# A change to a kernel

A Trainium2 kernel in Tile for eight cores. Each change is traced through the code before it is run; then its result is given, and at the end why.

## The inputs

From the reference program:

~~~python
D_MODEL = 2048
BATCH = 1
SEQ = 256
DEPTH = 1
GLA_HEADS = 4
GLA_DK = D_MODEL // 16
GLA_DV = D_MODEL // 8
GLA_GATE_RANK = 16
GLA_GATE_TAU = 16.0
GLA_CHUNK = 64
CONV_WIDTH = 4
NSA_HEADS = 8
NSA_KV_HEADS = 2
NSA_GROUP = NSA_HEADS // NSA_KV_HEADS
NSA_HEAD_DIM = 128
CMP_BLOCK = 32
CMP_STRIDE = 16
CMP_HIDDEN = 128
SEL_BLOCK = 64
SEL_TOPK = 16
WINDOW = 512
Q_BLOCK = 128
D_FF = -(-8 * D_MODEL // (3 * 256)) * 256
EPS = 1e-6
NEG = -1e30
GLA_QK = GLA_HEADS * GLA_DK
GLA_VW = GLA_HEADS * GLA_DV
GLA_QKV = 2 * GLA_QK + GLA_VW
NSA_QW = NSA_HEADS * NSA_HEAD_DIM
NSA_KVW = NSA_KV_HEADS * NSA_HEAD_DIM
MIX_WIDTH = GLA_VW + NSA_QW
PROJ_SIZES = (GLA_QKV, GLA_GATE_RANK, GLA_VW, NSA_QW, NSA_KVW, NSA_KVW, NSA_KVW, NSA_KVW, NSA_KVW, NSA_KVW, 3 * NSA_HEADS)
PROJ_WIDTH = sum(PROJ_SIZES)
kernel_name = 'hybrid_gla_nsa_block'
_drawn_inputs = setup_float32
def setup_float32(seed: int = 0) -> dict:
    key = jax.random.key(0)
    ks = jax.random.split(key, 22)
    def dense(k, shape, fan_in):
        return jax.random.normal(k, shape, jnp.float32) * fan_in ** -0.5
    def gain(k, d):
        return 1.0 + 0.02 * jax.random.normal(k, (DEPTH, d), jnp.float32)
    dh = NSA_HEAD_DIM
    return {
        'x': jax.random.normal(ks[0], (BATCH, SEQ, D_MODEL), jnp.float32),
        'attn_norm_g': gain(ks[1], D_MODEL),
        'w_in': dense(ks[2], (DEPTH, D_MODEL, PROJ_WIDTH), D_MODEL),
        'gla_conv_w': dense(ks[3], (DEPTH, CONV_WIDTH, GLA_QKV), CONV_WIDTH),
        'gla_gate_w2': dense(ks[4], (DEPTH, GLA_GATE_RANK, GLA_QK), GLA_GATE_RANK),
        'gla_gate_b': 0.02 * jax.random.normal(ks[5], (DEPTH, GLA_QK), jnp.float32),
        'gla_norm_g': gain(ks[6], GLA_DV),
        'nsa_q_norm_g': gain(ks[7], dh),
        'nsa_kc_norm_g': gain(ks[8], dh),
        'nsa_ks_norm_g': gain(ks[9], dh),
        'nsa_kw_norm_g': gain(ks[10], dh),
        'cmp_k_pos': 0.1 * jax.random.normal(ks[11], (DEPTH, CMP_BLOCK, dh), jnp.float32),
        'cmp_k_w1': dense(ks[12], (DEPTH, CMP_BLOCK * dh, CMP_HIDDEN), CMP_BLOCK * dh),
        'cmp_k_w2': dense(ks[13], (DEPTH, CMP_HIDDEN, dh), CMP_HIDDEN),
        'cmp_v_pos': 0.1 * jax.random.normal(ks[14], (DEPTH, CMP_BLOCK, dh), jnp.float32),
        'cmp_v_w1': dense(ks[15], (DEPTH, CMP_BLOCK * dh, CMP_HIDDEN), CMP_BLOCK * dh),
        'cmp_v_w2': dense(ks[16], (DEPTH, CMP_HIDDEN, dh), CMP_HIDDEN),
        'w_out': dense(ks[17], (DEPTH, MIX_WIDTH, D_MODEL), MIX_WIDTH),
        'ffn_norm_g': gain(ks[18], D_MODEL),
        'w_gate': dense(ks[19], (DEPTH, D_MODEL, D_FF), D_MODEL),
        'w_up': dense(ks[20], (DEPTH, D_MODEL, D_FF), D_MODEL),
        'w_down': dense(ks[21], (DEPTH, D_FF, D_MODEL), D_FF),
    }
def setup_float32(seed=0):
    import zlib
    import numpy as np
    out = dict(_drawn_inputs(seed))
    spreads = {}
    factors = {'attn_norm_g': 4.508,
     'gla_gate_w2': 4.034,
     'gla_gate_b': 187.674,
     'gla_norm_g': 6.426,
     'nsa_q_norm_g': 8.0,
     'nsa_kc_norm_g': 200.0,
     'nsa_ks_norm_g': 8.0,
     'nsa_kw_norm_g': 8.0,
     'cmp_k_pos': 8.0,
     'ffn_norm_g': 13.061,
     'cmp_v_pos': 8.0}
    for name, (base, spread) in spreads.items():
        noise = np.random.default_rng([zlib.crc32(name.encode()), seed]).standard_normal(out[name].shape)
        drawn = base * np.exp(spread * noise) if base else spread * noise
        out[name] = __import__('jax').numpy.asarray(drawn.astype(out[name].dtype))
    for name, factor in factors.items():
        out[name] = (out[name] * factor).astype(out[name].dtype)
    return out
def setup_inputs():
    return {k: jnp.asarray(v).astype(jnp.bfloat16) for k, v in setup_float32(0).items()}
~~~

## The kernel

This version passes the check below. Parts that the changes do not touch are left out, as marked.

~~~python
import concourse.bass as bass
from concourse import mybir
from concourse.masks import make_identity
F32 = mybir.dt.float32
F16 = mybir.dt.float16
BF = mybir.dt.bfloat16
A = mybir.ActivationFunctionType
OP = mybir.AluOpType
AX = mybir.AxisListType
ALL8 = ("core_a", "core_b", "hbm")
GROUPS = [list(range(8))]
EPS = 1e-6
NEG = -1e30
FF = 704
CHUNKS = ((0, 384), (384, 320))
def input_shard_spec():
    return {
        "w_out": (None, None, ALL8),
        "w_gate": (None, None, ALL8),
        "w_up": (None, None, ALL8),
        "w_down": (None, None, ALL8),
        "ffn_norm_g": (None, ALL8),
    }
def kernel(tc, ins, outs):
# ... lines 25 to 29 left out
    with (
        tc.tile_pool(name="sb", bufs=1) as sb,
        tc.tile_pool(name="wk", bufs=2) as wk,
# ... lines 33 to 35 left out
        tc.tile_pool(name="ps", bufs=8, space=bass.MemoryType.PSUM) as pp,
    ):
        ea = sb
        def bank(shape, dtype=F32, name="bk"):
            return pp.tile(shape, dtype, name=name, tag="bk")
        send_kv = sb.tile([128, 8, 256], F16, name="send_kv")
        recv_kv = sb.tile([128, 8, 256], F16, name="recv_kv")
        send_h = sb.tile([128, 30], F16, name="send_h")
        recv_h = sb.tile([128, 8, 30], F16, name="recv_h")
        send_d = sb.tile([128, 4], F32, name="send_d")
        recv_d = [sb.tile([128, 8, 4], F32, name=f"recv_d{i}") for i in range(5)]
        send_m = [sb.tile([128, 256], BF, name=f"send_m{i}") for i in range(2)]
        recv_m = [sb.tile([128, 8, 256], BF, name=f"recv_m{i}") for i in range(2)]
        send_g = [sb.tile([128, 128], F32, name=f"send_g{i}") for i in range(2)]
        recv_g = [sb.tile([128, 8, 128], F32, name=f"recv_g{i}") for i in range(2)]
        send_s = [sb.tile([128, 1], F32, name=f"send_s{i}") for i in range(2)]
        recv_s = [sb.tile([128, 8, 1], F32, name=f"recv_s{i}") for i in range(2)]
        send_f = [[sb.tile([128, 384], BF, name=f"send_f{i}{c}") for c in range(2)] for i in range(2)]
        recv_f = [[sb.tile([128, 8, 384], BF, name=f"recv_f{i}{c}") for c in range(2)] for i in range(2)]
        recv_n = [recv_f[i][0][:].rearrange("p r c -> p (r c)")[:, 0:2048].rearrange("p (r c) -> p r c", r=8) for i in range(2)]
        send_o = [sb.tile([128, 256], BF, name=f"send_o{i}") for i in range(2)]
        h32 = [sb.tile([128, 256], F32, name=f"h32{i}") for i in range(2)]
        rf = [sb.tile([128, 1], F32, name=f"rf{i}") for i in range(2)]
        rowT = sb.tile([128, 18], F32, name="rowT")
        wo = sb.tile([128, 16, 256], BF, name="wo")
        xm = sb.tile([128, 2, 256], BF, name="xm")
        wg = sb.tile([128, 16, FF], BF, name="wg")
        wu = sb.tile([128, 16, FF], BF, name="wu")
        id_bf = sb.tile([128, 128], BF, name="id_bf")
        id_f = sb.tile([128, 128], F32, name="id_f")
        ones_bf = sb.tile([128, 1], BF, name="ones_bf")
        hTs = [sb.tile([128, 2, 128], F32, name=f"hT{i}") for i in range(2)]
        sqhs = [sb.tile([128, 2, 128], BF, name=f"sqh{i}") for i in range(2)]
        mhalf = sb.tile([128, 4], F32, name="mhalf")
        recv_o = [wo[:].rearrange("p (i r) c -> p i r c", i=2)[:, i] for i in range(2)]
        recvs = [recv_kv, recv_h, *recv_d, *recv_m, *recv_g, *recv_s, *recv_f[0], *recv_f[1], wo]
        xt = ea.tile([128, 2, 2048], BF, name="xt")
# ... lines 73 to 75 left out
        rows = ea.tile([18, 128], BF, name="rows")
        nc.scalar.dma_start(out=rows[0:16, :], in_=ins["attn_norm_g"][0].rearrange("(k p) -> k p", p=128))
        nc.scalar.dma_start(out=rows[16:18, :], in_=ins["ffn_norm_g"][0].rearrange("(k p) -> k p", p=128))
        id_h = ea.tile([128, 128], F16, name="id_h")
        wz = ea.tile([128, 128], BF, name="wz")
        warm = ea.tile([128, 4], F32, name="warm")
        w = ea.tile([128, 16, 792], BF, name="w")
        wd = w[:].rearrange("p k n -> p (k n)")[:, 0:12288].rearrange("p (r m n) -> p r m n", r=8, m=6)
        nT = ea.tile([128, 16, 256], F16, name="nT")
        ssq = [ea.tile([128, 2], F32, name=f"ssq{i}") for i in range(2)]
        rstd = [ea.tile([128, 1], F32, name=f"rstd{i}") for i in range(2)]
        dg = [ea.tile([128, 128], F16, name=f"dg{i}") for i in range(2)]
# ... lines 88 to 91 left out
        SYNC = mybir.DependencyInfo(mybir.DependencyClass.Sync, mybir.DependencyReason.DATA)
        chain = []
        def track(d, *after):
            if len(chain) > 2:
                tc.add_manual_dep(d.ins, chain[-3].ins.name, SYNC, reason="bounded prefetch depth")
            for one in after:
                tc.add_manual_dep(d.ins, one.ins.name, SYNC, reason="the exchange goes first")
            chain.append(d)
        def load_ffn(c, qr, *after, which=(0, 1)):
            c0, n = CHUNKS[c]
            for dst, nm in [((wg, "w_gate"), (wu, "w_up"))[one] for one in which]:
                track(nc.sync.dma_start(
                    out=dst[:, qr * 4:qr * 4 + 4, c0:c0 + n],
                    in_=ins[nm][0][qr * 512:qr * 512 + 512, c0:c0 + n].rearrange("(k p) n -> p k n", p=128),
                ), *after)
        def load_part(c, k0, n_k, one, *after):
            c0, n = CHUNKS[c]
            dst, nm = ((wg, "w_gate"), (wu, "w_up"))[one]
            track(nc.sync.dma_start(
                out=dst[:, k0:k0 + n_k, c0:c0 + n],
                in_=ins[nm][0][k0 * 128:(k0 + n_k) * 128, c0:c0 + n].rearrange("(k p) n -> p k n", p=128),
            ), *after)
        def load_out(*after):
            track(nc.sync.dma_start(out=wo[:], in_=ins["w_out"][0].rearrange("(k p) n -> p k n", p=128)), *after)
            track(nc.sync.dma_start(out=xm[:], in_=x[:, bass.ds(pid * 256, 256)].rearrange("(i p) n -> p i n", p=128)))
        def keep_warm(n):
            pw = bank([128, 128])
            for _ in range(n):
                nc.tensor.matmul(pw[:], id_bf[:], id_bf[:], start=True, stop=True)
        def load_cols(dst0, n, src0):
            nc.sync.dma_start(
                out=w[:, :, dst0:dst0 + n],
                in_=w_in[:, src0].rearrange("(k p) n -> p k n", p=128),
            )
        def rsqrt_mean(dst, src, n):
            nc.vector.tensor_scalar(dst, src, 1.0 / n, EPS, OP.mult, OP.add)
            nc.gpsimd.tensor_tensor(dst, dst, mhalf[0:dst.shape[0], 0:dst.shape[1]], OP.pow)
        def prologue(warmups, early=None):
            nc.vector.memset(wz[:], 1.0)
            nc.vector.memset(mhalf[:], -0.5)
            nc.vector.memset(send_d[:], 0.0)
            nc.scalar.activation(warm[:], mhalf[:], A.Exp)
            make_identity(nc, id_bf[:])
            gather(s_d, recv_d[0], send_d)
            pw_ = bank([128, 128])
            for _ in range(warmups):
                nc.tensor.matmul(pw_[:], wz[:], wz[:], start=True, stop=True)
            nc.vector.memset(ones_bf[:], 1.0)
            for i in range(2):
                nc.vector.memset(send_f[i][1][64:128, 256:384], 0.0)
            if early is not None:
                early()
            nc.vector.tensor_copy(id_h[:], id_bf[:])
            pt = bank([128, 18], BF)
            nc.tensor.transpose(pt[:], rows[:], id_bf[0:18, 0:18])
            if warmups > 16:
                keep_warm(14)
            def square_sum(i, m):
                nc.scalar.activation(jka[:, 0:m], xt[:, i, 0:m], A.Square, scale=2048 ** -0.5, accum_out=ssq[i][:, 0:1])
                nc.vector.scalar_tensor_tensor(
                    jkb[:, 0:2048 - m], xt[:, i, m:2048], 1.0 / 2048, xt[:, i, m:2048], OP.mult, OP.mult,
                    accum_out=ssq[i][:, 1:2],
                )
            def inverse(i):
                nc.vector.scalar_tensor_tensor(rstd[i][:], ssq[i][:, 0:1], EPS, ssq[i][:, 1:2], OP.add, OP.add)
                nc.gpsimd.tensor_tensor(rstd[i][:], rstd[i][:], mhalf[:, 0:1], OP.pow)
# ... lines 158 to 162 left out
            nc.vector.tensor_copy(rowT[:], pt[:])
            nc.vector.tensor_copy(id_f[:], id_bf[:])
            for i in range(2):
                for kk in range(4):
                    pb = bank([128, 4, 128])
                    for a in range(4):
                        k = 4 * kk + a
                        nc.tensor.matmul(pb[:, a, :], xt[:, i, k * 128:(k + 1) * 128], dg[i][:], start=True, stop=True)
                    if kk % 2 == 0 or (i == 1 and kk == 3):
                        nc.vector.tensor_tensor(
# ... lines 173 to 178 left out
                        for a in range(4):
                            k = 4 * kk + a
                            nc.scalar.activation(nT[:, k, i * 128:(i + 1) * 128], pb[:, a, :], A.Copy, scale=rowT[:, k:k + 1])
        def proj_T(dst, c0, m):
            for k in range(16):
                nc.tensor.matmul(dst, w[:, k, c0:c0 + m], nT[:, k, :], start=k == 0, stop=k == 15)
        def proj(dst, i, c0, n):
            for k in range(16):
                nc.tensor.matmul(dst, nT[:, k, i * 128:(i + 1) * 128], w[:, k, c0:c0 + n], start=k == 0, stop=k == 15)
        with tc.collective(replica_groups=GROUPS, shared_outs=[r[:] for r in recvs], sems=17) as cc:
            s_d, s_kv, s_h, *s_all = cc.sems
            s_m, s_g, s_f, s_o, s_s, s_n = s_all[0:2], s_all[2:4], s_all[4:8], s_all[8:10], s_all[10:12], s_all[12:14]
            def gather(s, dst, src):
                dst, src = dst[:], src[:]
                n = cc.remote_dma_broadcast_einops(dst, src, remote_sem=s, repeat="R p f -> S p R f")
                cc.wait_inc(s, n, acquire=[dst])
            def send_on(s, dst, src):
                return cc.remote_dma_broadcast_einops(dst[:], src[:], remote_sem=s, repeat="R p f -> S p R f")
            def mixed_arrivals(i, n):
                cc.wait_inc(s_m[i], n, acquire=[recv_m[i][:], recv_d[3 + i][:]])
                cc.wait_inc(s_n[i], n, acquire=[recv_n[i][:], recv_d[3 + i][:]])
            def scatter(s, dst, src):
                dst, src = dst[:], src[:]
                n = cc.remote_dma_broadcast_einops(dst, src, remote_sem=s, rearrange="R P S F -> S P R F")
                cc.wait_inc(s, n, acquire=[dst])
            def nsa(kind):
                chain.clear()
                kv = "kv".index(kind)
                lo = 4 + 2 * kv
                j = nc.s_assert_within(pid, lo, lo + 1, skip_runtime_bounds_check_because="only cores lo and lo + 1 run this arm") - 4
                w1 = wg[:, :, 384:640]
                w2 = ea.tile([128, 128], BF, name="w2")
                rows3 = ea.tile([4, 128], BF, name="rows3")
                rowsp = ea.tile([16, 256], BF, name="rowsp")
                row3T = ea.tile([128, 4], F32, name="row3T")
                posT = ea.tile([128, 2, 16], F16, name="posT")
                qh = ea.tile([128, 2, 256], F16, name="qh")
                gate3 = ea.tile([128, 2, 6], F32, name="gate3")
                load_cols(0, 256, bass.ds(j * 256 + 4624, 256))
                load_cols(520, 128, bass.ds(j * 128 + 4112, 128))
                nc.sync.dma_start(out=rowsp[:], in_=ins[f"cmp_{kind}_pos"][0].rearrange("(g u) d -> g (u d)", u=2))
                for n, nm in enumerate(("nsa_q_norm_g", "nsa_kc_norm_g", "nsa_ks_norm_g", "nsa_kw_norm_g")):
                    nc.sync.dma_start(out=rows3[n:n + 1, :], in_=ins[nm][0:1, :])
                nc.sync.dma_start(out=w2[:], in_=ins[f"cmp_{kind}_w2"][0])
                load_cols(512, 6, bass.ds(j * 6 + 5648, 6))
                for half in range(2):
                    nc.sync.dma_start(
                        out=w[:, 8 * half:8 * half + 8, 256:512],
                        in_=w_in[1024 * half:1024 * half + 1024, bass.ds(j * 256 + 3088, 256)].rearrange("(k p) n -> p k n", p=128),
                    )
                nc.sync.dma_start(out=w1, in_=ins[f"cmp_{kind}_w1"][0].rearrange("(g p e) n -> p g (e n)", p=128, e=2))
                pw = ea.tile([128, 2, 2], F32, name="pw")
                perm = ea.tile([128, 2, 2, 128], F16, name="perm")
                def early():
                    nc.vector.memset(pw[:, 0, :], -0.5)
                    nc.vector.memset(pw[:, 1, :], 0.0)
                    nc.vector.memset(perm[:], 0.0)
                    nc.vector.memset(send_kv[:, 0:4, :], 0.0)
                prologue(32 if kv == 0 else 10, early)
                mcaus = ea.tile([128, 128], BF, name="mcaus")
# ... lines 239 to 242 left out
                mcmp = ea.tile([128, 2, 2, 15], BF, name="mcmp")
# ... lines 244 to 248 left out
                valid = ea.tile([128, 2], F32, name="valid")
# ... lines 250 to 256 left out
                gs = wk.tile([128, 3], F32, name="gs")
                rk = wk.tile([128, 2, 2], F32, name="rk")
                for i in range(2):
# ... lines 260 to 262 left out
                    if i == 1:
                        p3 = bank([128, 4], BF)
                        nc.tensor.transpose(p3[:], rows3[:], id_bf[0:4, 0:4])
                        ppos = bank([128, 2, 16], BF)
                        for e in range(2):
                            nc.tensor.transpose(ppos[:, e, :], rowsp[:, e::2], id_bf[0:16, 0:16])
                        nc.vector.tensor_copy(row3T[:], p3[:])
                        nc.vector.tensor_copy(posT[:], ppos[:])
                        nc.vector.tensor_scalar(gs[:], row3T[:, 1:4], row3T[:, 0:1], 128 ** -0.5, OP.mult, OP.mult)
                    for v in range(2):
                        kj = wk.tile([128, 128], F32, name="kj")
# ... lines 274 to 279 left out
                    )
                    kv_ready = nc.vector.tensor_tensor(
                        send_kv[:, 4:8, i * 128:(i + 1) * 128].rearrange("p (v two) d -> p v two d", two=2),
                        pk[:].rearrange("p (v d) -> p v d", v=2).unsqueeze(2).to_broadcast([128, 2, 2, 128]),
# ... lines 284 to 289 left out
                cT = ea.tile([128, 256], F16, name="cT")
# ... lines 291 to 293 left out
                ca = ea.tile([128, 2, 16, 15], F16, name="ca")
                def arrange():
                    pca = bank([128, 2, 256])
                    for e in range(2):
                        for u in range(2):
                            nc.tensor.matmul(pca[:, e, 0:255], perm[:, e, u, :], cT[:, u:u + 255], start=u == 0, stop=u == 1)
                    for e in range(2):
                        src = pca[:, e, :].rearrange("p (b g two) -> p g b two", g=8, two=2)[:, :, :, 0]
                        for half in range(2):
                            nc.vector.tensor_tensor(
                                ca[:, e, 8 * half:8 * half + 8, :], src[:, :, half:half + 15],
                                posT[:, e, 8 * half:8 * half + 8].unsqueeze(2).to_broadcast([128, 8, 15]), OP.add,
                            )
                ht = wk.tile([128, 15], F32, name="ht")
                hb = wk.tile([128, 15], F16, name="hb")
                zz = wk.tile([15, 128], F16, name="zz")
                dzz = wk.tile([15, 2, 15], F16, name="dzz")
                zj = wk.tile([15, 128], F32, name="zj")
                rc = wk.tile([15, 1], F32, name="rc")
                rq = [ea.tile([128, 2], F32, name=f"rq{i}") for i in range(2)]
                gt = wk.tile([128, 2, 6], F32, name="gt")
                qT = ea.tile([128, 2, 2, 128], F16, name="qT")
                kT = ea.tile([128, 2, 256], F16, name="kT")
                kvs = recv_kv[:, 4:8, :].rearrange("p s (i d) -> p s i d", i=2)
                pqs = [None, None]
                def gate_logits(i):
                    nc.scalar.activation(gt[:, i, :], pqs[i][:, 256:262], A.Tanh, scale=0.5)
                def turn_q(i, pqt):
                    for hh in range(2):
                        nc.tensor.transpose(pqt[:, hh, :], qh[:, i, hh * 128:(hh + 1) * 128], id_h[:])
                    nc.scalar.copy(qT[:, i], pqt[:])
# ... lines 325 to 329 left out
                for hh in range(2):
                    qj = wk.tile([128, 128], F32, name="qj")
# ... lines 332 to 340 left out
                )
                ph = bank([128, 15])
                pqt = [bank([128, 2, 128], F16) for _ in range(2)]
                pks = [bank([128, 256], F16) for _ in range(2)]
# ... lines 345 to 350 left out
                for hh in range(2):
                    qj = wk.tile([128, 128], F32, name="qj")
# ... lines 353 to 358 left out
                for n in range(32):
                    g, e = n // 2, n % 2
                    nc.tensor.matmul(ph[:], w1[:, g, e * 128:(e + 1) * 128], ca[:, e, g, :], start=n == 0, stop=n == 31)
                    if n == 19:
                        for a in range(2):
# ... lines 364 to 367 left out
                        for hh in range(2):
                            nc.tensor.transpose(pqt[1][:, hh, :], qh[:, 1, hh * 128:(hh + 1) * 128], id_h[:])
                nc.scalar.activation(ht[:], ph[:], A.Tanh, scale=0.5)
                nc.scalar.copy(qT[:, 1], pqt[1][:])
                nc.vector.scalar_tensor_tensor(hb[:], ht[:], 1.0, ph[:], OP.add, OP.mult)
                gate_logits(1)
                nc.gpsimd.tensor_scalar(gate3[:], gt[:], 0.5, 0.5, OP.mult, OP.add)
# ... lines 375 to 379 left out
                nms = [ea.tile([128, 2, 2], F32, name=f"nm{i}") for i in range(2)]
                sms = [ea.tile([128, 2, 2], F32, name=f"sm{i}") for i in range(2)]
                cfs = [ea.tile([128, 2, 2], F32, name=f"cf{i}") for i in range(2)]
                dcf = after_x[:, 0:1024].rearrange("p (u t) -> p u t", u=8)
                def top(i, hh):
                    nc.vector.tensor_reduce(nms[i][:, hh, :], pscs[i, hh][:], AX.X, OP.max, negate=True)
                    if i == 1:
                        nc.vector.tensor_tensor(
                            nms[1][:, hh, :], nms[1][:, hh, :], rq[1][:, hh:hh + 1].to_broadcast([128, 2]), OP.mult
                        )
                def exps(i, hh, parts=(0, 1)):
                    if parts[0] == 0:
                        prs[i, hh] = ea.tile([128, 2, 128 * (i + 1)], BF, name=f"pr{i}{hh}")
                    pr = prs[i, hh]
                    for a in parts:
                        nc.scalar.activation(
                            pr[:, a, :], pscs[i, hh][:, a, :], A.Exp, scale=rq[1][:, hh:hh + 1] if i == 1 else 1.0,
                            bias=nms[i][:, hh, a:a + 1], accum_out=sms[i][:, hh, a:a + 1],
                        )
                def scores(i, hh):
                    S = 128 * (i + 1)
                    ps_ = pscs[i, hh] = bank([128, 2, S])
                    for a in range(2):
                        nc.tensor.matmul(ps_[:, a, :], qT[:, i, hh, :], kT[:, a, 0:S], start=True, stop=False)
                        nc.tensor.matmul(ps_[:, a, S - 128:S], id_bf[:], mcaus[:], start=False, stop=True)
                def weights(i, done=False):
                    if not done:
                        nc.vector.reciprocal(cfs[i][:], sms[i][:])
                    nc.vector.tensor_tensor(
                        cfs[i][:], cfs[i][:], gate3[:, i, :].rearrange("p (h c) -> p h c", c=3)[:, :, 1:3], OP.mult
                    )
                def weigh(i, hh, on=nc.vector, parts=(0, 1)):
                    for a in parts:
                        on.tensor_scalar(dcf[:, 4 * i + 2 * hh + a, :], id_bf[:], cfs[i][:, hh, a:a + 1], None, OP.mult)
                poms = {}
                prTs = {}
                ppts = {}
                def spread(i, hh, copy):
                    prT = prTs[i, hh] = ea.tile([128, 2, 128 * (i + 1)], BF, name=f"prT{i}{hh}")
                    copy(prT[:], ppts[i, hh][:])
                def turn(i, hh, copy=None):
                    S = 128 * (i + 1)
                    ppt = ppts[i, hh] = bank([128, 2, S])
                    for a in range(2):
                        for t in range(i + 1):
                            nc.tensor.matmul(
                                ppt[:, a, t * 128:(t + 1) * 128], prs[i, hh][:, a, t * 128:(t + 1) * 128],
                                dcf[:, 4 * i + 2 * hh + a, :], start=True, stop=True,
                            )
                    if copy is not None:
                        spread(i, hh, copy)
                def values(i, hh):
                    po = poms[i, hh] = bank([128, 128])
                    for a in range(2):
                        for t in range(i + 1):
                            nc.tensor.matmul(
                                po[:], kvs[:, 2 * a + 1, t, :], prTs[i, hh][:, a, t * 128:(t + 1) * 128],
                                start=a == 0 and t == 0, stop=False,
                            )
                kcT = ea.tile([128, 15], F16, name="kcT")
                vcT = ea.tile([128, 15], F16, name="vcT")
                vc = ea.tile([15, 128], F16, name="vc")
                sc = [wk.tile([128, 2, 15], F32, name=f"sc{i}") for i in range(2)]
                sg = [wk.tile([128, 2, 15], F32, name=f"sgc{i}") for i in range(2)]
                mx4 = wk.tile([128, 4], F32, name="mx4")
                smc = [wk.tile([128, 2], F32, name=f"smc{i}") for i in range(2)]
                pcb = [wk.tile([128, 2, 15], BF, name=f"pcb{i}") for i in range(2)]
                def wide(ap):
                    return ap.unsqueeze(2).to_broadcast([128, 2, 15])
                def blend_sum(i):
                    nc.vector.tensor_reduce(smc[i][:], sc[i][:], AX.X, OP.add)
                    nc.gpsimd.tensor_tensor(sg[i][:], sc[i][:], wide(gate3[:, i, 0::3]), OP.mult)
                def blend(i):
                    nc.vector.tensor_tensor(pcb[i][:], sg[i][:], wide(smc[i][:]), OP.mult)
                pcT = wk.tile([15, 2, 2, 128], BF, name="pcT")
                ppcs = {}
                def turn_blocks(i, copy=nc.vector.tensor_copy):
                    ppc = ppcs[i] = bank([15, 2, 128], BF)
                    for hh in range(2):
                        nc.tensor.transpose(ppc[:, hh, :], pcb[i][:, hh, :], id_bf[:])
                    if copy is not None:
                        copy(pcT[:, i], ppc[:])
                def blocks(i):
                    for hh in range(2):
                        nc.tensor.matmul(poms[i, hh][:], vc[:], pcT[:, i, hh, :], start=False, stop=True)
                scores(0, 0)
                nc.tensor.matmul(pz[:], hb[:], w2[:], start=True, stop=True)
                scores(0, 1)
                scores(1, 0)
                pzt = bank([128, 2, 15])
                scores(1, 1)
                pwarm = bank([128, 128])
                def stay_warm(n):
                    for _ in range(n):
                        nc.tensor.matmul(pwarm[:], id_bf[:], id_bf[:], start=True, stop=True)
                def top_part(i, hh, a):
                    return nc.vector.tensor_reduce(nms[i][:, hh, a:a + 1], pscs[i, hh][:, a, :], AX.X, OP.max, negate=True)
                def top_scale(hh):
                    nc.vector.tensor_tensor(
                        nms[1][:, hh, :], nms[1][:, hh, :], rq[1][:, hh:hh + 1].to_broadcast([128, 2]), OP.mult
                    )
# ... lines 481 to 490 left out
                top_part(1, 0, 1)
                stay_warm(4)
                nc.tensor.matmul(pzt[:].rearrange("p n b -> p (n b)"), zz[:], dzz[:].rearrange("p n b -> p (n b)"), start=True, stop=True)
                h_ready = nc.vector.tensor_copy(send_h[:].rearrange("p (n b) -> p n b", n=2), pzt[:])
                gather(s_h, recv_h, send_h)
                stay_warm(21)
                top_scale(0)
                nc.vector.reciprocal(cfs[0][:], sms[0][:])
                top_part(1, 1, 0)
                exps(1, 0)
                weights(0, done=True)
                top_part(1, 1, 1)
                nc.vector.tensor_scalar(kcT[:], recv_h[:, kv + 4, 0:15], gs[:, 0:1], None, OP.mult)
# ... lines 504 to 509 left out
                for i, hh in units:
                    u = 2 * i + hh
                    nc.tensor.matmul(pcc[:, u, :], qT[:, i, hh, :], kcT[:], start=True, stop=False)
                    nc.tensor.matmul(pcc[:, u, :], id_bf[:], mcmp[:, i, hh, :], start=False, stop=True)
                pvc = bank([15, 128], F16)
                nc.tensor.transpose(pvc[:], vcT[:], id_h[:])
                nc.scalar.copy(vc[:], pvc[:])
                turn(0, 0)
                nc.vector.tensor_reduce(mx4[:], pcc[:], AX.X, OP.max)
                stay_warm(5)
                turn(0, 1)
                nc.vector.tensor_tensor(sc[0][:], pcc[:, 0:2, :], wide(mx4[:, 0:2]), OP.subtract)
                nc.vector.tensor_tensor(sc[1][:], pcc[:, 2:4, :], wide(mx4[:, 2:4]), OP.subtract)
                nc.scalar.activation(sc[0][:], sc[0][:], A.Exp)
                spread(0, 0, nc.scalar.copy)
                exps(1, 1, (1,))
                spread(0, 1, nc.scalar.copy)
                nc.vector.tensor_tensor(sc[1][:], sc[1][:], wide(rq[1][:]), OP.mult)
                nc.scalar.activation(sc[1][:], sc[1][:], A.Exp)
                blend_sum(0)
                nc.vector.reciprocal(smc[0][:], smc[0][:])
                values(0, 0)
                stay_warm(5)
                blend(0)
                turn_blocks(0, None)
                nc.vector.reciprocal(cfs[1][:], sms[1][:])
                values(0, 1)
                stay_warm(6)
                weights(1, done=True)
                weigh(1, 1, on=nc.gpsimd, parts=(0,))
                weigh(1, 0, parts=(0,))
                nc.vector.tensor_copy(pcT[:, 0], ppcs[0][:])
                weigh(1, 0, parts=(1,))
                blend_sum(1)
                weigh(1, 1, parts=(1,))
                blocks(0)
                turn(1, 0)
                m0_ready = nc.scalar.copy(send_m[0][:, 0:128], poms[0, 0][:])
                nc.vector.tensor_copy(send_m[0][:, 128:256], poms[0, 1][:])
                mixed_arrivals(0, send_on(s_n[0], recv_n[0], send_m[0]))
                nc.vector.reciprocal(smc[1][:], smc[1][:])
                blend(1)
                stay_warm(2)
                spread(1, 0, nc.scalar.copy)
                prT11 = prTs[1, 1] = ea.tile([128, 2, 256], BF, name="prT11")
                for a, copy in enumerate((nc.vector.tensor_copy, nc.scalar.copy)):
                    ppt = bank([128, 256])
                    for t in range(2):
                        nc.tensor.matmul(
                            ppt[:, t * 128:(t + 1) * 128], prs[1, 1][:, a, t * 128:(t + 1) * 128], dcf[:, 6 + a, :],
                            start=True, stop=True,
                        )
                    copy(prT11[:, a, :], ppt[:])
                stay_warm(2)
                turn_blocks(1)
                stay_warm(1)
                values(1, 0)
                values(1, 1)
                blocks(1)
                nc.scalar.copy(send_m[1][:, 0:128], poms[1, 0][:])
                m_ready = nc.vector.tensor_copy(send_m[1][:, 128:256], poms[1, 1][:])
                mixed_arrivals(1, send_on(s_n[1], recv_n[1], send_m[1]))
                load_out(kv_ready)
                load_part(0, 0, 3, 0)
                load_part(0, 3, 1, 0, c_ready)
                load_ffn(0, 0, c_ready, which=(1,))
                load_ffn(0, 1, c_ready)
                load_ffn(0, 2, m0_ready, which=(0,))
            def gla():
                h = nc.s_assert_within(pid, 0, 3, skip_runtime_bounds_check_because="this arm runs on cores 0 to 3 only")
                chain.clear()
                load_cols(256, 16, slice(2048, 2064))
                load_cols(272, 128, bass.ds(h * 128 + 512, 128))
                gw2 = ea.tile([16, 128], BF, name="gw2")
                nc.sync.dma_start(out=gw2[:], in_=ins["gla_gate_w2"][0][:, bass.ds(h * 128, 128)])
                rows2 = ea.tile([17, 128], BF, name="rows2")
                cw = ins["gla_conv_w"][0]
                for c, c0 in enumerate((h * 128, h * 128 + 512, h * 256 + 1024, h * 256 + 1152)):
                    nc.sync.dma_start(out=rows2[4 * c:4 * c + 4, :], in_=cw[:, bass.ds(c0, 128)])
                nc.sync.dma_start(out=rows2[16:17, :], in_=ins["gla_gate_b"][0:1, bass.ds(h * 128, 128)])
                load_cols(400, 128, bass.ds(h * 128, 128))
                load_cols(528, 256, bass.ds(h * 256 + 1024, 256))
                load_cols(0, 256, bass.ds(h * 256 + 2064, 256))
                gnb = ea.tile([128, 256], BF, name="gnb")
                nc.sync.dma_start(out=gnb[:], in_=ins["gla_norm_g"][0:1, :].to_broadcast([128, 256]))
                load_out()
                load_ffn(0, 0)
                load_ffn(0, 1)
                load_ffn(0, 2, which=(0,))
                prologue(10)
                gather(s_kv, recv_d[1], send_d)
                gather(s_h, recv_d[2], send_d)
                for i in range(2):
                    send_on(s_n[i], recv_d[3 + i], send_d)
                tri = ea.tile([128, 128], F32, name="tri")
                nc.gpsimd.memset(tri[:], 1.0)
                nc.gpsimd.affine_select(
                    out=tri[:], in_=tri[:], pattern=[[1, 128]], compare_op=OP.is_ge, fill=0.0, base=0, channel_multiplier=-1
                )
                st = ea.tile([128, 384], BF, name="st")
# ... lines 610 to 613 left out
                row2T = ea.tile([128, 17], F32, name="row2T")
                lrT = ea.tile([16, 256], F16, name="lrT")
                uq = [ea.tile([128, 256], F16, name=f"uq{c}") for c in range(4)]
                diag = ea.tile([128, 16, 128], F16, name="diag")
                qk = ea.tile([128, 4, 256], BF, name="qk")
                Bc = ea.tile([128, 256], F32, name="Bc")
                qt = ea.tile([128, 256], BF, name="qt")
                vt = ea.tile([128, 2, 256], BF, name="vt")
                plr = [bank([128, 16]) for _ in range(2)]
                lr = ea.tile([128, 2, 16], F16, name="lr")
# ... lines 624 to 630 left out
                def diags(c, on=nc.vector):
                    for t in range(4):
                        jj = 4 * c + t
                        on.tensor_scalar(diag[:, jj, :], id_h[:], row2T[:, jj:jj + 1], None, OP.mult)
                pus, ths, pcv = {}, {}, {}
                def project(c, c0, between=None):
                    pu = pus[c] = bank([128, 256])
                    for k in range(16):
                        nc.tensor.matmul(pu[:], w[:, k, c0:c0 + 128], nT[:, k, :], start=k == 0, stop=k == 15)
                        if between is not None:
                            between(k)
                def keep(c):
                    nc.vector.tensor_copy(uq[c][:], pus[c][:])
                def conv(c):
                    pv = pcv[c] = bank([128, 256])
                    for t in (3, 2, 1, 0):
                        s = 3 - t
                        nc.tensor.matmul(pv[:, s:256], diag[:, 4 * c + t, :], uq[c][:, 0:256 - s], start=t == 3, stop=t == 0)
                    th = ths[c] = wk.tile([128, 256], F32, name="th")
                    nc.scalar.activation(th[:], pv[:], A.Tanh, scale=0.5)
                def silu(c):
                    nc.vector.scalar_tensor_tensor(qk[:, c, :], ths[c][:], 1.0, pcv[c][:], OP.add, OP.mult)
# ... lines 653 to 655 left out
                def gate_logits(k):
                    if k == 1:
                        nc.tensor.transpose(p2[:], rows2[:], id_bf[0:17, 0:17])
                        nc.vector.tensor_copy(row2T[:], p2[:])
                    if k == 6:
                        for i in range(2):
                            nc.tensor.transpose(plt[:, i * 128:(i + 1) * 128], lr[:, i, :], id_h[:])
                        nc.scalar.copy(lrT[:], plt[:])
                    if k == 12:
                        nc.tensor.matmul(pz[:], gw2[:], lrT[:], start=True, stop=True)
                project(1, 272, gate_logits)
                diags(1)
                diags(2, nc.gpsimd)
                diags(3, nc.gpsimd)
                za = ea.tile([128, 256], F32, name="za")
                zm = ea.tile([128, 256], F32, name="zm")
# ... lines 672 to 680 left out
                refs = wk.tile([128, 8], F32, name="refs")
                nc.vector.tensor_scalar(refs[:], Bc[:, 15::32], 1.0 / 16, None, OP.mult)
                qx = ea.tile([128, 256], F32, name="qx")
                bq = ea.tile([128, 256], F32, name="bq")
                def decays(rs):
                    for r in rs:
                        n = 32 * (r + 1)
                        nc.scalar.activation(kx[:, r, 0:n], Bc[:, 0:n], A.Exp, scale=-1.0 / 16, bias=refs[:, r:r + 1])
                def keys(rs):
                    for r in rs:
                        n = 32 * (r + 1)
                        nc.vector.scalar_tensor_tensor(
                            ke[:, r, 0:n], kx[:, r, 0:n], 1e30, qk[:, 1, 0:n], OP.min, OP.mult
                        )
# ... lines 695 to 719 left out
                def similarity(k):
                    if k == 3:
                        pst = bank([128, 384])
                        for r in range(8):
                            nc.tensor.matmul(
                                pst[:, 32 * r:32 * r + 32], ke[:, r, 0:128], qt[:, 32 * r:32 * r + 32], start=True, stop=True
                            )
                        for r in range(4, 8):
                            nc.tensor.matmul(
                                pst[:, 128 + 32 * r:160 + 32 * r], ke[:, r, 128:256], qt[:, 32 * r:32 * r + 32],
                                start=True, stop=True,
                            )
                        nc.scalar.copy(st[:, 128:256], pst[:, 128:256])
# ... lines 733 to 738 left out
                def out_gate(i, between, then=None):
                    pog = bank([128, 256])
                    for k in range(16):
                        nc.tensor.matmul(pog[:], nT[:, k, i * 128:(i + 1) * 128], w[:, k, 0:256], start=k == 0, stop=k == 15)
                        between(k)
                    sg = wk.tile([128, 256], F32, name="sg")
                    if then is not None:
                        then()
                    nc.scalar.activation(sg[:], pog[:], A.Tanh, scale=0.5)
                    nc.vector.scalar_tensor_tensor(sg[:], sg[:], 1.0, pog[:], OP.add, OP.mult)
                    return sg
                def turn_v(k):
                    similarity(k)
                    if k == 12:
                        pvs = [bank([128, 256], BF) for _ in range(2)]
                        for i in range(2):
                            for c in range(2):
                                nc.tensor.transpose(pvs[i][:, c * 128:(c + 1) * 128], qk[:, 2 + c, i * 128:(i + 1) * 128], id_bf[:])
                        nc.vector.tensor_copy(vt[:, 0, :], pvs[0][:])
                        nc.scalar.copy(vt[:, 1, :], pvs[1][:])
                rs = [wk.tile([128, 1], F32, name=f"rs{i}") for i in range(2)]
                pos_ = []
                mxs = [wk.tile([128, 256], BF, name=f"mx{i}") for i in range(2)]
                pms = []
                def turn_mixed(i):
                    pms.append(bank([128, 256], BF))
                    for c in range(2):
                        nc.tensor.transpose(pms[i][:, c * 128:(c + 1) * 128], mxs[i][:, c * 128:(c + 1) * 128], id_bf[:])
                def send_mixed(i):
                    ready = nc.scalar.copy(send_m[i][:], pms[i][:])
                    mixed_arrivals(i, send_on(s_m[i], recv_m[i], send_m[i]))
                    return ready
                sg0 = out_gate(0, turn_v)
                yr = wk.tile([128, 256], F32, name="jk")
                def mix(k):
                    if k == 1:
                        for i in range(2):
                            po = bank([128, 256])
                            pos_.append(po)
                            if i == 0:
                                nc.tensor.matmul(po[:], st[:, 0:128], vt[:, 0, :], start=True, stop=True)
                            else:
                                nc.tensor.matmul(po[:], st[:, 128:256], vt[:, 0, :], start=True, stop=False)
                                nc.tensor.matmul(po[:], st[:, 256:384], vt[:, 1, :], start=False, stop=True)
                            jk = wk.tile([128, 256], F32, name="jk")
                            nc.scalar.activation(jk[:], po[:], A.Square, scale=1.0 / 16, accum_out=rs[i][:])
                            nc.vector.tensor_scalar(rs[i][:], rs[i][:], 4.0, 4 * EPS, OP.mult, OP.add)
                            nc.gpsimd.tensor_tensor(rs[i][:], rs[i][:], mhalf[:, 0:1], OP.pow)
                            if i == 0:
                                nc.vector.tensor_tensor(sg0[:], sg0[:], gnb[:], OP.mult)
                        nc.vector.scalar_tensor_tensor(mxs[0][:], pos_[0][:], rs[0][:], sg0[:], OP.mult, OP.mult)
                        nc.vector.scalar_tensor_tensor(yr[:], pos_[1][:], rs[1][:], gnb[:], OP.mult, OP.mult)
                    if k == 14:
                        turn_mixed(0)
                sg1 = out_gate(1, mix, lambda: send_mixed(0))
                nc.vector.tensor_tensor(mxs[1][:], yr[:], sg1[:], OP.mult)
                turn_mixed(1)
                m_ready = send_mixed(1)
                load_ffn(0, 2, m_ready, which=(1,))
            def tail(warmups, late):
                keep_warm(warmups)
                def send_squares(i):
                    pss = bank([128, 1])
                    for c in range(2):
                        nc.tensor.matmul(pss[:], sqhs[i][:, c, :], ones_bf[:], start=c == 0, stop=c == 1)
                    nc.vector.tensor_copy(send_s[i][:], pss[:])
                    gather(s_s[i], recv_s[i], send_s[i])
                def root(i):
                    nc.vector.tensor_reduce(rf[i][:], recv_s[i][:].rearrange("p r o -> p o r"), AX.X, OP.add)
                    rsqrt_mean(rf[i][:], rf[i][:], 1)
                for i in range(2):
                    sqh = sqhs[i]
                    phs = []
                    def part(c, ks):
                        for k in ks:
                            nc.tensor.matmul(
                                phs[c][:], wo[:, k, c * 128:(c + 1) * 128],
                                (recv_m if k < 8 else recv_n)[i][:, k // 2, (k % 2) * 128:(k % 2) * 128 + 128],
                                start=False, stop=k == 15,
                            )
                    for c in range(2):
                        ph = bank([128, 128])
                        phs.append(ph)
                        nc.tensor.matmul(ph[:], xm[:, i, c * 128:(c + 1) * 128], id_bf[:], start=True, stop=False)
                    for c in range(2):
                        part(c, range(8))
                    for c in range(2):
                        ph = phs[c]
                        part(c, range(8, 16))
                        g_ready = nc.vector.tensor_scalar(
                            send_g[i][:, c * 64:(c + 1) * 64].bitcast(BF), ph[:], rowT[:, 16 + c:17 + c], None, OP.mult
                        )
                        nc.scalar.activation(sqh[:, c, :], ph[:], A.Square, scale=2048 ** -0.5)
                        if (i, c) == (1, 0):
                            send_squares(0)
                    gather(s_g[i], recv_g[i], send_g[i])
                    if i == 0:
                        if late:
                            load_ffn(0, 2, g_ready, which=(1,))
                        load_ffn(0, 3, g_ready)
                        load_ffn(1, 0, g_ready)
                    for c in range(2):
                        nc.scalar.copy(hTs[i][:, c, :], phs[c][:])
                for qr in range(1, 4):
                    load_ffn(1, qr, g_ready)
                wdn = ins["w_down"][0].rearrange("(r f) n -> f r n", r=8)
                for m in range(5):
                    track(nc.sync.dma_start(out=wd[:, :, m, :], in_=wdn[m * 128:m * 128 + 128]))
                for e in range(2):
                    track(nc.sync.dma_start(out=wd[64 * e:64 * e + 64, 0::2, 5, :], in_=wdn[640:704, e::2]))
                def finish(i, c, hd):
                    n = CHUNKS[c][1]
                    phd = bank([128, 3, 128], BF)
                    for m in range(3):
                        mw = min(128, n - 128 * m)
                        nc.tensor.transpose(phd[0:mw, m, :], hd[:, m * 128:m * 128 + mw], id_bf[:])
                    sf = send_f[i][c][:].rearrange("p (m t) -> p m t", m=3)
                    if c == 0:
# ... lines 857 to 861 left out
                def h_rows(i):
                    pht = bank([128, 256])
                    for c in range(2):
                        nc.tensor.transpose(pht[:, c * 128:(c + 1) * 128], hTs[i][:, c, :], id_f[:])
                    nc.scalar.copy(h32[i][:], pht[:])
# ... lines 867 to 869 left out
                def down(i, ks):
                    if pds[i] is None:
                        pds[i] = bank([128, 256], name=f"pd{i}")
                    for n in ks:
                        c, r, m = tiles[n]
                        nc.tensor.matmul(
                            pds[i][:], recv_f[i][c][:, r, m * 128:m * 128 + 128], wd[:, r, 3 * c + m, :],
                            start=n == 0, stop=n == 43,
                        )
                def pair_up(i):
                    last = recv_f[i][1][:, :, 256:384]
                    nc.vector.tensor_copy(last[64:128, 0::2, :], last[0:64, 1::2, :])
                pending = None
                for c, (c0, n) in enumerate(CHUNKS):
                    for i in range(2):
# ... lines 885 to 895 left out
                                if pending is not None:
                                    finish(*pending)
                                if c == 1:
                                    h_rows(i)
                        sl = wk.tile([128, 384], F32, name="sl")
                        nc.scalar.activation(sl[:, 0:n], pg[:], A.Silu, scale=rf[i][:])
                        hd = wk.tile([128, 384], BF, name="hd")
                        nc.vector.scalar_tensor_tensor(hd[:, 0:n], pu[:], rf[i][:], sl[:, 0:n], OP.mult, OP.mult)
                        pending = (i, c, hd)
                down(0, range(0, 8))
                finish(*pending)
                pair_up(0)
                down(0, range(8, 44))
                pair_up(1)
                for i in range(2):
                    if i == 1:
                        down(1, range(44))
                    nc.vector.tensor_tensor(send_o[i][:], pds[i][:], h32[i][:], OP.add)
                    gather(s_o[i], recv_o[i], send_o[i])
                    nc.sync.dma_start(
                        out=out[0, i * 128:(i + 1) * 128, :], in_=recv_o[i].rearrange("p r c -> p (r c)")
                    )
            with tc.If(pid >= 4) as arm:
                with tc.If(pid < 6) as half:
                    nsa("k")
                    tail(1, True)
                with half.Else():
                    nsa("v")
                    tail(1, True)
            with arm.Else():
                gla()
                tail(12, False)
~~~

## The check

Each version is built for the chip and then run in the instruction-level simulator with its race detector on. The run must end, and the outputs must be finite and agree with the reference within bounds. A version can fail by a data race, a semaphore race, a deadlock, NaN or inf, wrong values, a read of memory that it has not written, or a refusal by the build. The simulator fills memory that was never written with NaN and refuses most reads of bytes that still belong to an earlier tile. Tile gives a tile its slot at its first write; tiles of one tag take their slots in the order in which the code first writes them, while other ready work may be reordered; a deadlock over slots is found when the kernel is built.

## Change 1, to the kernel above

~~~diff
--- before.py
+++ after.py
@@ -201,8 +201,16 @@
                 dst, src = dst[:], src[:]
                 n = cc.remote_dma_broadcast_einops(dst, src, remote_sem=s, rearrange="R P S F -> S P R F")
                 cc.wait_inc(s, n, acquire=[dst])
+            outs_ = [[], []]
+            def open_out(i):
+                for c in range(2):
+                    ph = bank([128, 128])
+                    outs_[i].append(ph)
+                    nc.tensor.matmul(ph[:], xm[:, i, c * 128:(c + 1) * 128], id_bf[:], start=True, stop=False)
             def nsa(kind):
                 chain.clear()
+                for o in outs_:
+                    o.clear()
                 kv = "kv".index(kind)
                 lo = 4 + 2 * kv
                 j = nc.s_assert_within(pid, lo, lo + 1, skip_runtime_bounds_check_because="only cores lo and lo + 1 run this arm") - 4
@@ -534,7 +542,7 @@
                 turn_blocks(0, None)
                 nc.vector.reciprocal(cfs[1][:], sms[1][:])
                 values(0, 1)
-                stay_warm(6)
+                stay_warm(8)
                 weights(1, done=True)
                 weigh(1, 1, on=nc.gpsimd, parts=(0,))
                 weigh(1, 0, parts=(0,))
@@ -562,7 +570,7 @@
                     copy(prT11[:, a, :], ppt[:])
                 stay_warm(2)
                 turn_blocks(1)
-                stay_warm(1)
+                open_out(0)
                 values(1, 0)
                 values(1, 1)
                 blocks(1)
@@ -578,6 +586,8 @@
             def gla():
                 h = nc.s_assert_within(pid, 0, 3, skip_runtime_bounds_check_because="this arm runs on cores 0 to 3 only")
                 chain.clear()
+                for o in outs_:
+                    o.clear()
                 load_cols(256, 16, slice(2048, 2064))
                 load_cols(272, 128, bass.ds(h * 128 + 512, 128))
                 gw2 = ea.tile([16, 128], BF, name="gw2")
@@ -796,7 +806,9 @@
                 m_ready = send_mixed(1)
                 load_ffn(0, 2, m_ready, which=(1,))
             def tail(warmups, late):
-                keep_warm(warmups)
+                if warmups:
+                    open_out(0)
+                    keep_warm(warmups)
                 def send_squares(i):
                     pss = bank([128, 1])
                     for c in range(2):
@@ -808,7 +820,7 @@
                     rsqrt_mean(rf[i][:], rf[i][:], 1)
                 for i in range(2):
                     sqh = sqhs[i]
-                    phs = []
+                    phs = outs_[i]
                     def part(c, ks):
                         for k in ks:
                             nc.tensor.matmul(
@@ -816,10 +828,8 @@
                                 (recv_m if k < 8 else recv_n)[i][:, k // 2, (k % 2) * 128:(k % 2) * 128 + 128],
                                 start=False, stop=k == 15,
                             )
-                    for c in range(2):
-                        ph = bank([128, 128])
-                        phs.append(ph)
-                        nc.tensor.matmul(ph[:], xm[:, i, c * 128:(c + 1) * 128], id_bf[:], start=True, stop=False)
+                    if i == 1:
+                        open_out(1)
                     for c in range(2):
                         part(c, range(8))
                     for c in range(2):
@@ -918,10 +928,10 @@
             with tc.If(pid >= 4) as arm:
                 with tc.If(pid < 6) as half:
                     nsa("k")
-                    tail(1, True)
+                    tail(0, True)
                 with half.Else():
                     nsa("v")
-                    tail(1, True)
+                    tail(0, True)
             with arm.Else():
                 gla()
                 tail(12, False)
~~~

### Trace

1. The hunks, in the diff's order.
 - Beside `scatter`: a list pair `outs_` and a helper `open_out(i)`. The helper writes two PSUM tiles [128,128] F32 of tag "bk" from `xm` and `id_bf`. `nsa` gains a clear of both lists.
 - In `nsa`: `stay_warm(6)` becomes `stay_warm(8)`, two more matmuls into `pwarm`.
 - In `nsa`: `stay_warm(1)` after `turn_blocks(1)` becomes `open_out(0)`.
 - In `gla`: the same clear of both lists.
 - In `tail`: `keep_warm(warmups)` becomes conditional, preceded there by `open_out(0)`.
 - In `tail`: `phs = []` becomes `phs = outs_[i]`.
 - In `tail`: the opening matmuls leave the loop body, and only `if i == 1: open_out(1)` stays.
 - The calls: `tail(1, True)` becomes `tail(0, True)` in both nsa arms; `tail(12, False)` is unchanged.
 No semaphore, collective, DMA or SBUF tile is added.

2. The lists. In the k arm, `nsa` clears both, `open_out(0)` appends two tiles to `outs_[0]`, then `tail(0, True)` skips the `if warmups:` block. At i=0 `phs` holds two tiles. At i=1 `open_out(1)` fills `outs_[1]`, which `phs` already names, before `part(0, range(8))` indexes it. The v arm clears and repeats. In the gla arm, `gla` clears, and `tail(12, False)` calls `open_out(0)` because 12 is true. Each list therefore holds exactly two tiles of its own arm, and a stale tile of another arm is never picked up; the `o.clear()` lines settle that.

3. Accumulation flags. Each opening matmul has `start=True, stop=False`. `part` then adds 16 matmuls with `start=False`, with `stop=k == 15`. Does another group's start clear the bits in between? In nsa, `values(1, 0)`, `values(1, 1)` and `blocks(1)` now run between opening and `part`, with `start=True` on their own tiles. The Trainium skill, on the PSUM page, says that a first matmul clears the written bits of the whole 2 KiB bank on the quadrants it writes. Each "bk" tile is padded to a bank of its own, so `poms[1, 0]` and `poms[1, 1]` lie in banks other than the open ones. No bits are lost.

4. Slots, tag "bk", 8 banks. At `open_out(0)` in nsa, which tiles can still be live? The `ppt` tiles of the (1,1) unit end with their copies, `ppc` of `turn_blocks(1)` ends with its copy into `pcT[:, 1]`, and `pwarm` has its last use in the `stay_warm(2)` just above. All of those ends come earlier in the code than the new writes. Then `outs_[0]` takes 2, and `poms[1, 0]` and `poms[1, 1]` take 2, released by the copies into `send_m[1]`. So the two banks held into `tail` leave 6 for the others. In `tail` at i=1 there are 2 old, 2 new and one `pss`, that is 5. The i=0 pair ends with the `nc.scalar.copy(hTs[i][:, c, :], phs[c][:])` lines, whose inputs do not depend on a later bank. No slot cycle comes from the new tiles.

5. The stay_warm and keep_warm changes. `stay_warm(8)` writes `pwarm`, already allocated at its first `stay_warm` use, and nothing reads it; on PE two more matmuls sit before the `turn(1, 0)` matmuls. The removed `stay_warm(1)` carried no data. The removed `keep_warm(1)` in nsa allocated a bank with no reader, so no consumer loses a wait. These changes are only timing.

6. Operand legality of the moved matmul. `xm[:, i, c * 128:(c + 1) * 128]` is BF [128,128], `id_bf` is BF [128,128], and the output is F32 [128,128], 512 bytes in one bank. Same operands as before, legal for TensorE.

7. Who writes `xm` before the moved read? The tile is `xm = sb.tile([128, 2, 256], BF, name="xm")`, in a pool with bufs=1. The printed writer is the second `track` in `load_out`: `track(nc.sync.dma_start(out=xm[:], in_=x[:, bass.ds(pid * 256, 256)]...))`. `load_out` must therefore be called before `open_out(0)` in each arm.

8. The gla arm. `load_out()` stands after the `gnb` load and before `prologue(10)`, far ahead of `tail(12, False)`. The matmul in `open_out(0)` comes later in the trace, so a read-after-write wait on the DMA is drawn. This arm closes.

9. The nsa arm. The order of lines is: `turn_blocks(1)`, `open_out(0)`, `values(1, 0)`, `values(1, 1)`, `blocks(1)`, the two copies into `send_m[1]`, `mixed_arrivals(1, send_on(...))`, and only then `load_out(kv_ready)`. So the call that fills `xm` comes after the matmuls that read it. In the earlier version the readers were in `tail`, which follows the whole of `nsa`, so they came after `load_out`.

10. Could reordering place the DMA first? Dependencies are recorded as each instruction is traced. `open_out(0)` reads `xm` with no earlier writer in this arm, so no wait on the DMA is drawn. The later DMA gets a write-after-read edge on the matmul, so the DMA is even held behind the read. `kv_ready` on `load_out` only adds waits to the DMA and hides nothing. On every schedule the read precedes the write.

11. Could `xm` hold the data from somewhere else? `xm` is not in `recvs`, so no peer writes it. The `If` arms exclude one another: cores 4 and 5 run only the k arm, cores 6 and 7 only the v arm. Loads in the other arms do not run on these cores. Some lines of `nsa` are left out, but the printed `load_out(kv_ready)` is the arm's load of both `wo` and `xm`, and a second one earlier would be redundant. In the k arm, traced first, the read even comes before the tile's first write, at which Tile would give it a slot.

12. Consequence. `xm[:, 0, 0:128]` and `xm[:, 0, 128:256]` are read on cores 4 to 7 with no write behind them. The bytes are either without a slot, which is caught when the kernel is built, or never written, which the simulator fills with NaN. If the read were allowed, NaN would enter `phs` at i=0, then `send_g[0]` and `sqhs[0]`, and through the gathers every core's rows.

13. The remaining place, `open_out(1)` in `tail` at i=1, reads `xm[:, 1, ...]` after `load_out` in all arms, and its readers wait on the DMA. It closes.

14. Weighing. The lists, flags, banks and operands hold. The one fault is certain and independent of schedule: in both nsa arms the opening matmuls read `xm` ahead of `load_out(kv_ready)`. A NaN in the outputs would be a later effect of the same read. The forecast is a failure by a read of memory not yet written.

Verdict before the run: it reads memory that it has not written, or goes out of bounds (chance of passing: 3 in 100).

### Result

The version read memory that it had not written, or went out of bounds.

~~~text
concourse.bass_interp.WorkerFailure: Worker process crashed during simulation: 5 (exit code 1), 6 (exit code 1), 7 (exit code 1), 8 (exit code 1)
Worker 5 raised RuntimeError: Attempt to read data for sbuf tensor xm_150 (id: 44) accessed memory that's uninitialized
(The other workers' errors are in this exception's `raised`, and on stderr.)
~~~

## Trying a fix

Step 9 found this fault. The tensor `xm_150` in worker 5's message is its `xm`. The four crashed workers, 5 to 8, match in number the `nsa` cores 4 to 7. A repair has to trace `load_out(kv_ready)` ahead of `open_out(0)` in `nsa`.

~~~diff
--- before.py
+++ after.py
@@ -571,4 +571,5 @@
                 stay_warm(2)
                 turn_blocks(1)
+                load_out(kv_ready)
                 open_out(0)
                 values(1, 0)
@@ -578,5 +579,4 @@
                 m_ready = nc.vector.tensor_copy(send_m[1][:, 128:256], poms[1, 1][:])
                 mixed_arrivals(1, send_on(s_n[1], recv_n[1], send_m[1]))
-                load_out(kv_ready)
                 load_part(0, 0, 3, 0)
                 load_part(0, 3, 1, 0, c_ready)
~~~

The opening matmuls now find the DMA into `xm` as an earlier writer and wait for it, in both `nsa` arms. `kv_ready` already exists, and the entries of `chain` keep their order. The DMA needs nothing from the later matmuls, so no cycle is visible. Two open banks plus `poms[1, 0]` and `poms[1, 1]` fit in eight. A race fault that the refused read hid is the remaining risk, and it looks small. Chance of passing: 88 in 100.

The patched version passed the check.

The run confirms that the moved load closes the fault and that no second one lay behind it; the patched version was not run on a chip. It cures the fault and keeps the change whole. No other printed place needs mending, since `gla` loads `xm` before `tail`.

## Why change 1 failed

Tile draws dependencies in the order in which the code issues accesses, so a read waits only for a writer that stands before it. Before the change, the readers of `xm` stood in `tail`, after all of `nsa`, and that position gave them their wait.

A chip would be harmed too (not run): the matmul would multiply whatever bytes lie in `xm`, and the wrong residual would go on through `send_g` and `sqhs`.

The trace in hindsight. The forecast was right. Steps 9 and 10 decided it.

Two details are false, and neither bears on the verdict. Step 3 gives `start=True` to `blocks(1)` as well, but its matmuls have `start=False, stop=True` and continue the groups that `values` opened. Step 10 says that `kv_ready` adds waits to the DMA that fills `xm`, but `load_out` passes `*after` only to the `wo` load.

Step 12 left two ways open, "either without a slot, which is caught when the kernel is built, or never written". The result settles it: the build went through and the simulator refused the read itself, before any NaN could spread. Step 11 rested partly on left-out lines of `nsa`, judging a second load redundant; the message confirms that none had filled `xm`. Step 4 counted banks without the lines left out of `tail`; the patched version, which keeps `open_out(0)` at the same place, built and ran.

To carry over. When a read is moved earlier in a Tile kernel, find in each arm the call that writes its buffer and check that it comes first in the code, since a later write gives the read nothing to wait for.
